# A change to a kernel

A Trainium2 kernel in Tile for eight cores. Each change is traced through the code before it is run; then its result is given, and at the end why.

## The inputs

From the reference program:

~~~python
D_MODEL = 1024
BATCH = 1
SEQ = 512
DEPTH = 2
HEAD_DIM = 64
N_HEADS_TOTAL = D_MODEL // HEAD_DIM
N_HEADS_A = N_HEADS_TOTAL // 4
N_HEADS_B = N_HEADS_TOTAL // 4
N_HEADS_C = N_HEADS_TOTAL // 2
N_KV_C = N_HEADS_C // 4
N_IDX_HEADS = 4
IDX_DIM = HEAD_DIM
TOPK_MAX = 256
WINDOW = 128
BLOCK = 128
ROPE_THETA = 10000.0
NORM_EPS = 1e-6
MIX_WIDTH = N_HEADS_TOTAL * HEAD_DIM
D_FF = -(-8 * D_MODEL // (3 * 256)) * 256
_COLS = (N_HEADS_A * HEAD_DIM, HEAD_DIM, HEAD_DIM,
         N_IDX_HEADS * IDX_DIM, IDX_DIM, N_IDX_HEADS,
         N_HEADS_B * HEAD_DIM, N_HEADS_B * HEAD_DIM, N_HEADS_B * HEAD_DIM,
         N_HEADS_C * HEAD_DIM, N_KV_C * HEAD_DIM, N_KV_C * HEAD_DIM)
IN_COLS = sum(_COLS)
kernel_name = "hymba_style_dsa_stickbreak_swa_hybrid"
_drawn_inputs = setup_float32
def setup_float32(seed: int = 0) -> dict:
    key = jax.random.key(0)
    ks = jax.random.split(key, 20)
    f = jnp.float32
    D = D_MODEL
    def nrm(k, shape, scale):
        return jax.random.normal(k, shape, f) * scale
    def gain(k, shape):
        return 1.0 + 0.02 * jax.random.normal(k, shape, f)
    return {
        "x": nrm(ks[0], (BATCH, SEQ, D), 1.0),
        "c": nrm(ks[1], (BATCH, D), 1.0),
        "ln1": gain(ks[2], (DEPTH, D)),
        "ln2": gain(ks[3], (DEPTH, D)),
        "w_mod": nrm(ks[4], (DEPTH, D, 6 * D), 0.5 * D ** -0.5),
        "b_mod": nrm(ks[5], (DEPTH, 6 * D), 0.02),
        "w_in": nrm(ks[6], (DEPTH, D, IN_COLS), D ** -0.5),
        "qn_a": gain(ks[7], (DEPTH, HEAD_DIM)),
        "kn_a": gain(ks[8], (DEPTH, HEAD_DIM)),
        "qn_c": gain(ks[9], (DEPTH, HEAD_DIM)),
        "kn_c": gain(ks[10], (DEPTH, HEAD_DIM)),
        "sinks": nrm(ks[11], (DEPTH, N_HEADS_C), 0.5),
        "g_out": gain(ks[12], (DEPTH, N_HEADS_TOTAL, HEAD_DIM)),
        "w_o": nrm(ks[13], (DEPTH, MIX_WIDTH, D), MIX_WIDTH ** -0.5),
        "w_gate": nrm(ks[14], (DEPTH, D, D_FF), D ** -0.5),
        "w_up": nrm(ks[15], (DEPTH, D, D_FF), D ** -0.5),
        "w_down": nrm(ks[16], (DEPTH, D_FF, D), D_FF ** -0.5),
    }
def setup_float32(seed=0):
    import zlib
    import numpy as np
    out = dict(_drawn_inputs(seed))
    spreads = {}
    factors = {'ln1': 4.147,
     'ln2': 6.673,
     'qn_a': 8.0,
     'kn_a': 8.0,
     'qn_c': 8.0,
     'kn_c': 8.0,
     'sinks': 26.856,
     'g_out': 6.208}
    for name, (base, spread) in spreads.items():
        noise = np.random.default_rng([zlib.crc32(name.encode()), seed]).standard_normal(out[name].shape)
        drawn = base * np.exp(spread * noise) if base else spread * noise
        out[name] = __import__('jax').numpy.asarray(drawn.astype(out[name].dtype))
    for name, factor in factors.items():
        out[name] = (out[name] * factor).astype(out[name].dtype)
    return out
def setup_inputs():
    return {k: jnp.asarray(v).astype(jnp.bfloat16) for k, v in setup_float32(0).items()}
~~~

## The kernel

This version passes the check below. Parts that the changes do not touch are left out, as marked.

~~~python
import numpy as np
import ml_dtypes
import concourse.bass as bass
from concourse import mybir
F32 = mybir.dt.float32
F32R = mybir.dt.float32r
F16 = mybir.dt.float16
BF16 = mybir.dt.bfloat16
ACT = mybir.ActivationFunctionType
ALU = mybir.AluOpType
AX = mybir.AxisListType
GROUPS = [list(range(8))]
ALL8 = ("core_a", "core_b", "hbm")
NEG = -1.0e30
EPS = 1e-6
L = 512
T = 64
IN_COLS = 2244
def input_shard_spec():
    return {
        "x": (None, ALL8, None),
        "c": (None, ALL8),
        "w_mod": (None, ALL8, None),
        "w_gate": (None, None, ALL8),
        "w_up": (None, None, ALL8),
        "w_down": (None, ALL8, None),
    }
# ... lines 28 to 71 left out
def kernel(tc, ins, outs):
    nc = tc.nc
    V, S, G, PE, SP = nc.vector, nc.scalar, nc.gpsimd, nc.tensor, nc.sync
    tab = {k: nc.inline_tensor(v, name="tab_" + k) for k, v in _tables().items()}
    S.preload_act_table_set("natural_log_exp_and_others")
    with tc.sbuf_pool(name="const", bufs=1) as cp, tc.sbuf_pool(name="wts", bufs=1) as wp, \
            tc.sbuf_pool(name="work", bufs=1) as kp, tc.psum_pool(name="ps", bufs=1) as pp, \
            tc.tile_pool(name="dram", bufs=1, space=bass.MemoryType.DRAM) as dp, \
            tc.manual_schedule():
        def ps(i):
            return pp.tile([128, 512], F32, tag=f"bank{i}", name=f"bank{i}")
        def w(shape, dt, name, bufs=1):
            return kp.tile(shape, dt, tag=name, name=name, bufs=bufs)
        def after(inst, dep):
            tc.add_manual_dep(inst.ins if hasattr(inst, "ins") else inst, dep, mybir.DependencyInfo(mybir.DependencyClass.Sync, mybir.DependencyReason.DATA))
        def mid(ap, n):
            return ap.unsqueeze(1).to_broadcast([ap.shape[0], n, ap.shape[1]])
        def bc(ap, n):
            return ap.unsqueeze(2).to_broadcast([ap.shape[0], ap.shape[1], n])
        ccol = cp.tile([128, 1], BF16, name="ccol")
        SP.dma_start(out=ccol[:], in_=ins["c"].rearrange("a (p o) -> p (a o)", o=1), allow_slow_non_contiguous=True)
        wm = [wp.tile([128, 6144], BF16, tag="wm", name="wm"), None]
        SP.dma_start(out=wm[0][:, 0:2048], in_=ins["w_mod"][0, :, 0:2048])
        xrow = cp.tile([64, 1024], BF16, name="xrow")
        SP.dma_start(out=xrow[:], in_=ins["x"][0])
        cb = cp.tile([128, 5, 128], BF16, name="cb")
        SP.dma_start(out=cb[:], in_=tab["cb"][:, :, :])
        vrow = cp.tile([128, 128], BF16, name="vrow")
        SP.dma_start(out=vrow[0:96], in_=ins["b_mod"].rearrange("l (t p) -> (l t) p", p=128))
        SP.dma_start(out=vrow[96:112], in_=ins["ln1"].rearrange("l (t p) -> (l t) p", p=128))
        SP.dma_start(out=vrow[112:128], in_=ins["ln2"].rearrange("l (t p) -> (l t) p", p=128))
        win = [None, None]
        def win_tile(l):
            win[l] = wp.tile([128, 8, IN_COLS], BF16, tag="win", name="win")
        def load_win(l, a, b, k0=0, k1=8):
            src = ins["w_in"][l].rearrange("(k p) c -> p k c", p=128)
            return SP.dma_start(out=win[l][:, k0:k1, a:b], in_=src[:, k0:k1, a:b])
        cf = cp.tile([128, 320], F32, name="cf")
        win_tile(0)
        idxb = cp.tile([128, 256], F32, name="idxb")
        bm = cp.tile([128, 4, T], BF16, name="bm")
        cm = cp.tile([128, 192], BF16, name="cm")
        rope = cp.tile([128, 2, T], F32, name="rope")
        grow = cp.tile([16, 128], BF16, name="grow")
        qrow = cp.tile([8, 64], BF16, name="qrow")
        srow = cp.tile([1, 16], BF16, name="srow")
        wts = {}
        def load_wo(l):
            t = wp.tile([128, 8, 1024], BF16, tag="wo", name="wo")
            src = ins["w_o"][l].rearrange("(k p) c -> p k c", p=128)
            wts["wo", l] = t
            return [SP.dma_start(out=t[:, k:k + 2, :], in_=src[:, k:k + 2, :]) for k in (2, 4, 6, 0)]
        def load_gu(l):
            for nm in ("w_gate", "w_up"):
                t = wp.tile([128, 8, 352], BF16, tag=nm, name=nm)
                src = ins[nm][l].rearrange("(k p) c -> p k c", p=128)
                wts[nm, l] = t
            for k in (0, 4):
                for nm in ("w_gate", "w_up"):
                    src = ins[nm][l].rearrange("(k p) c -> p k c", p=128)
                    SP.dma_start(out=wts[nm, l][:, k:k + 4], in_=src[:, k:k + 4])
        def load_wd(l):
            t = wp.tile([128, 3, 1024], BF16, tag="wd", name="wd")
            src = ins["w_down"][l]
            wts["wd", l] = t
            return [SP.dma_start(out=t[:, 0:2, :], in_=src[0:256].rearrange("(k p) c -> p k c", p=128)),
                    SP.dma_start(out=t[0:96, 2, :], in_=src[256:352])]
        def load_ffn(l):
            load_gu(l)
            load_wd(l)
        identb = cb[:, 0, :]
        ntri, nones = cb[:, 1, :], cb[:, 2, :]
        esel = [cb[:, 3, :], cb[:, 4, :]]
        perm, pair, identf = cf[:, 0:128], cf[:, 128:192], cf[:, 192:320]
        onesD = cp.tile([128, 128], F32R, name="onesD")
        V.memset(onesD[:].bitcast(F32), 1.0 / 1024)
        blkC = cp.tile([128, 128], F32R, name="blkC")
        V.memset(blkC[:].bitcast(F32), 0.0)
        V.memset(blkC[0:64, 0:64].bitcast(F32), 1.0 / 64)
        V.memset(blkC[64:128, 64:128].bitcast(F32), 1.0 / 64)
        blk2 = cp.tile([128, 2], F32, name="blk2")
        V.memset(blk2[:], 0.0)
        V.memset(blk2[0:64, 0:1], 1.0 / 64)
        V.memset(blk2[64:128, 1:2], 1.0 / 64)
        zrow = cp.tile([1, 512], BF16, name="zrow")
        V.memset(zrow[:], 0.0)
        onerow = cp.tile([1, 128], BF16, name="onerow")
        V.memset(onerow[:], 1.0)
        onesb = cp.tile([128, 128], BF16, name="onesb")
        V.memset(onesb[:], 1.0 / 1024)
        epsc = cp.tile([128, 1], F32, name="epsc")
        V.memset(epsc[:], EPS)
        vdram = dp.tile([640, 448], F16, name="vdram")
        zpad = cp.tile([128, 448], F16, name="zpad")
        G.memset(zpad[:], 0.0)
        kcall = cp.tile([128, 10, T], F32, name="kcall")
        G.memset(kcall[:, 0:2, :], 0.0)
        pidg = nc.gpsimd.partition_id()
        wz = cp.tile([128, 512], BF16, name="wz")
        G.memset(wz[:], 0.0)
        def warm(n, bank):
            p = ps(bank)
            for _ in range(n):
                PE.matmul(p[:], lhsT=wz[:, 0:128], rhs=wz[:], start=True, stop=True)
        warm(5, 5)
        ce = w([128, 1], F32, "ce")
        S.activation(ce[:], ccol[:], ACT.Exp, scale=-1.0)
        for i, nm in enumerate(("qn_a", "kn_a", "qn_c", "kn_c")):
            S.dma_start(out=qrow[2 * i:2 * i + 2, :], in_=ins[nm][:, :])
        S.dma_start(out=grow[:], in_=ins["g_out"].rearrange("l (t a) d -> (l t) (a d)", a=2))
        S.dma_start(out=srow[:], in_=ins["sinks"].rearrange("(o l) h -> o (l h)", o=1))
        V.tensor_scalar(ce[:], ce[:], 1.0, None, ALU.add)
        V.reciprocal(ce[:], ce[:])
        cact = w([128, 1], F32, "cact")
        V.tensor_tensor(cact[:], ce[:], ccol[:], ALU.mult)
        chl = cp.tile([128, 2], F16, name="chl")
        V.tensor_copy(chl[:, 0:1], cact[:])
        V.tensor_tensor(chl[:, 1:2], cact[:], chl[:, 0:1], ALU.subtract)
        modT = cp.tile([128, 96], F32, name="modT")
        bvT = cp.tile([128, 128], F32, name="bvT")
        gT = cp.tile([128, 16], F32, name="gT")
        qgT = cp.tile([128, 16], F32, name="qgT")
        sinkb = cp.tile([128, 2, 4], F32, name="sinkb")
        nsinkb = cp.tile([128, 2, 4], F32, name="nsinkb")
        gp = cp.tile([128, 2, 2, 8], F32, name="gp")
        parta = cp.tile([128, 16], F32, name="parta")
        malla = cp.tile([128, 8, 16], F32, name="malla")
        partb = [cp.tile([128, 32], F32, name="partb0"), cp.tile([128, 48], F32, name="partb1")]
        mallb = [cp.tile([128, 8, 32], F32, name="mallb0"), cp.tile([128, 8, 48], F32, name="mallb1")]
        def mod_mm(l, ts, bank):
            p = ps(bank)
            for i, t in enumerate(ts):
                PE.matmul(p[:, 2 * i:2 * i + 2], lhsT=wm[l][:, t * 128:(t + 1) * 128], rhs=chl[:], start=True, stop=True)
            return p
        def mod_part(l, ts, part, c0, bank):
            n = len(ts)
            p = mod_mm(l, ts, bank)
            return V.tensor_reduce(part[:, c0:c0 + n], p[:, 0:2 * n].rearrange("p (n h) -> p n h", h=2), AX.X, ALU.add)
        def mod_fin_g(l, p, n, part):
            pc = w([128, 2 * n], F32, f"modpc{l}")
            S.copy(pc[:], p[:, 0:2 * n])
            return G.tensor_tensor(part[:], pc[:, 0::2], pc[:, 1::2], ALU.add)
        def mod_reduce(al, o, n, eng):
            eng.tensor_reduce(modT[:, o:o + n], al[:].rearrange("p r n -> p n r"), AX.X, ALU.add)
            eng.tensor_tensor(modT[:, o:o + n], modT[:, o:o + n], bvT[:, o:o + n], ALU.add)
        def modcol(l, chunk):
            return modT[:, l * 48 + chunk * 8: l * 48 + chunk * 8 + 8]
        def prep_gp(l, j, eng):
            eng.scalar_tensor_tensor(gp[:, l, j, :], modcol(l, 1 if j == 0 else 4), 1.0,
                                     bvT[:, 96 + j * 16 + l * 8:][:, 0:8], ALU.add, ALU.mult)
        def rsqrt(out, src):
            S.activation(out, src, ACT.Ln, bias=epsc[:])
            S.activation(out, out, ACT.Exp, scale=-0.5)
# ... lines 225 to 232 left out
        pid = nc.sync.partition_id()
        SP.dma_start(out=rope[:], in_=tab["rope"][bass.ds(pid, 1), :, :].rearrange("a p (c t) -> (a p) c t", c=2))
        SP.dma_start(out=cf[:], in_=tab["cf"][:, :])
        load_win(0, 0, 384)
        load_win(0, 1988, 2116)
        SP.dma_start(out=idxb[:], in_=tab["idxb"][bass.ds(pid, 1), :, :].rearrange("a p c -> (a p) c"))
        SP.dma_start(out=vdram[0:128, :], in_=zpad[:])
        px = [ps(6), ps(7)]
        for k in range(8):
# ... lines 242 to 245 left out
        def xview(t, half):
            return t[:, 4 * half:4 * half + 4, :]
        def norm_stats(xs, bank, exact, hook=None):
            rs = w([128, T], F32, "rs")
            p = ps(bank)
# ... lines 251 to 270 left out
        sq = w([128, 8, T], F32R, "sq")
        pn0 = ps(2)
        for half in range(2):
# ... lines 274 to 279 left out
        qd = cp.tile([8, 2, 128], BF16, name="qd")
        G.tensor_copy(qd[:, 0, :].rearrange("r (a d) -> r a d", a=2), mid(qrow[:], 2))
        for a in range(2):
            G.tensor_copy(qd[:, 1, a * 64:(a + 1) * 64].rearrange("r (h d) -> r h d", h=2),
                          qrow[:].rearrange("r (h d) -> r h d", h=2)[:, ::-1, :])
        for i in range(2):
            PE.matmul(pgn[:, 32 + 8 * i:40 + 8 * i], lhsT=qd[:, i, :], rhs=identb[0:8, 0:8], start=True, stop=True)
        warm(10, 5)
        rs = w([128, T], F32, "rs")
        V.tensor_reduce(rs[:], pn0[:, 0:4 * T].rearrange("p (k t) -> p t k", t=T), AX.X, ALU.add)
        rsqrt(rs[:], rs[:])
        S.copy(gT[:], pgn[:, 0:16])
        S.copy(qgT[:], pgn[:, 32:48])
        mod_reduce(malla, 0, 16, V)
        prep_gp(0, 0, V)
        nt = w([128, 8, T], F32, "nt")
        for half in range(2):
# ... lines 297 to 299 left out
        def tables(l):
            ct = cp.tile([128, 2, 4, T], F32, name=f"ctab{l}")
            cq = cp.tile([128, 2, T], F32, name=f"cqtab{l}")
            for cs in range(2):
                def gcol(i):
                    return qgT[:, 8 * cs + 2 * i + l: 8 * cs + 2 * i + l + 1]
                G.tensor_scalar(ct[:, cs, 0, :], rope[:, cs, :], gcol(1), None, ALU.mult)
                G.tensor_scalar(ct[:, cs, 1, :], rope[:, cs, :], gcol(3), None, ALU.mult)
                G.tensor_scalar(ct[:, cs, 2, :], rope[:, cs, :], gcol(0), 0.125, ALU.mult, ALU.mult)
                G.tensor_copy(ct[:, cs, 3, :], ct[:, cs, 2, :])
                G.tensor_scalar(cq[:, cs, :], rope[:, cs, :], gcol(2), 0.125, ALU.mult, ALU.mult)
            return ct, cq
# ... lines 312 to 317 left out
        lo, hi = slice(0, 64), slice(64, 128)
        hsplit = [slice(0, 4), slice(4, 8)]
        for l in range(2):
            W = win[l]
# ... lines 322 to 344 left out
            ctA, ctC = tabs[l]
            def proj(out, off, m, pair_h=True, ks=range(8)):
                hs = (hh, hl) if pair_h else (hh,)
                for k in ks:
                    for h in hs:
                        PE.matmul(out, lhsT=W[:, k, off:off + m], rhs=h[:, k, :],
                                  start=(k == 0 and h is hh), stop=(k == 7 and h is hs[-1]))
            def proj1(out, off, m, h):
                for k in range(8):
                    PE.matmul(out, lhsT=W[:, k, off:off + m], rhs=h[:, k, :],
                              start=(k == 0 and h is hh), stop=(k == 7 and h is hl))
# ... lines 356 to 369 left out
            iki = cc.remote_dma_broadcast_einops(kiall[:], ki1[:], remote_sem=ski, repeat="R p t -> S p R t")
            cc.wait_inc(ski, iki, acquire=[kiall[:]])
            if l == 0:
                d = load_win(0, 708, 1476)
                after(d, lastki.ins.name)
                SP.dma_start(out=bm[:], in_=tab["bm"][bass.ds(pid, 1), :, :].rearrange("a p (k t) -> (a p) k t", k=4))
                SP.dma_start(out=cm[:], in_=tab["cm"][bass.ds(pid, 1), :, :].rearrange("a p c -> (a p) c"))
                load_win(0, 1476, 1988)
                load_win(0, 2116, 2244)
                SP.dma_start(out=wm[0][:, 2048:6144], in_=ins["w_mod"][0, :, 2048:6144])
            proj(pI2[:, 64:128], 512, 128)
            S.copy(rawi[:, 1:3, :].rearrange("p a t -> p (a t)"), pI2[:, 0:128])
            pW = ps(5)
            for k in range(8):
# ... lines 384 to 432 left out
            cc.wait_inc(skc, ikc, acquire=[kcall[:, 2:10, :]])
            ika = cc.remote_dma_broadcast_einops(kaall[:], ka1[:], remote_sem=ska, repeat="R p t -> S p R t")
            cc.wait_inc(ska, ika, acquire=[kaall[:]])
            pS = ps(5)
            def pairsum(i):
                for kh in range(2):
                    PE.matmul(pS[kh * 64:(kh + 1) * 64, 0:256], lhsT=pairw[:, i, :], rhs=rel[i][:, kh * 256:(kh + 1) * 256],
                              start=(i == 0), stop=(i == 1))
# ... lines 441 to 446 left out
            def topk(a, b):
                for i in range(a, b):
                    cur = sc if i == 0 else tkw
                    V.max(top[:, 8 * i:8 * i + 8], cur[:])
                    if i < 15:
                        V.match_replace(tkw[:], top[:, 8 * i:8 * i + 8], cur[:], -3.0e38)
# ... lines 453 to 473 left out
            G.tensor_tensor(t3a[:], t3a[:], t1a[:], ALU.add)
            qa = w([64, 4, T], F32, "qa")
            for a, half in ((0, lo), (1, hi)):
                G.tensor_tensor(qa[:, a::2, :], t3a[half], rna[half], ALU.mult)
            cround = 15 if l == 0 else 12
            topk(0, cround)
            proj(pB[:, 64:128], 964 + 128, 128, False)
            kb = w([128, 2, T], F16, "kb")
            S.copy(kb[:].rearrange("p a t -> p (a t)"), pB[:, 0:128])
            ikb = cc.remote_dma_broadcast_einops(kball[:], kb[:], remote_sem=skb, repeat="R p i t -> S p i R t")
            cc.wait_inc(skb, ikb, acquire=[kball[:]])
            pV = ps(1)
            v16 = w([64, 448], F16, "v16")
            qb = w([128, 2, T], F16, "qb")
            def proj_v(parts):
                for a, b, off in parts:
                    for k in range(8):
                        PE.matmul(pV[0:64, a:b], lhsT=hh[:, k, :], rhs=W[:, k, off:off + b - a],
                                  start=(k == 0), stop=(k == 7))
            def proj_qb():
                proj(pB[:, 128:192], 708, 128, False)
                proj(pB[:, 192:256], 708 + 128, 128, False)
                S.mul(qb[:].rearrange("p a t -> p (a t)"), pB[:, 128:256], 0.125)
            pC = ps(7)
            rawc = w([128, 4 * T], F32, "rawc")
            sqc = w([128, 4 * T], F32, "sqc")
            proj_qb()
            for i in range(4):
                proj(pC[:, i * T:(i + 1) * T], 1476 + 128 * i, 128)
            S.copy(rawc[:], pC[:, 0:4 * T])
            S.activation(sqc[:], pC[:, 0:4 * T], ACT.Square)
            proj_v(((64, 320, 1220),))
            pRc, pNc = ps(6), ps(5)
            PE.matmul(pRc[:, 0:4 * T], lhsT=perm, rhs=rawc[:], start=True, stop=True)
            for tt in range(2):
                for u in range(4):
                    PE.matmul(pNc[tt * 64:(tt + 1) * 64, u:u + 1], lhsT=sqc[:, u * T:(u + 1) * T], rhs=blk2[:, tt:tt + 1],
                              start=True, stop=True)
            rawp = w([128, 4 * T], F32, "rawp")
            S.copy(rawp[:], pRc[:, 0:4 * T])
            rnc = w([128, 4], F32, "rnc")
            rsqrt(rnc[:], pNc[:, 0:4])
# ... lines 516 to 519 left out
            r4 = lambda t_: t_[:].rearrange("p (a t) -> p a t", t=T)
            G.tensor_tensor(t1c[:], r4(rawc), mid(ctC[:, 0], 4), ALU.mult)
            G.tensor_tensor(t3c[:], r4(rawp), mid(ctC[:, 1], 4), ALU.mult)
            qc = w([128, 4, T], F32, "qc")
            for g, dst in ((0, lo), (1, hi)):
                for a, half in ((0, lo), (1, hi)):
                    G.tensor_tensor(qc[dst, a::2, :], t3c[half, 2 * g:2 * g + 2, :], t1c[half, 2 * g:2 * g + 2, :], ALU.add)
            iv = cc.remote_dma_broadcast_einops(vdram[128:640, :], v16[:], remote_sem=sv, repeat="R t c -> S (R t) c")
            cc.wait_inc(sv, iv, acquire=[vdram[128:640, :]])
            if l == 0:
# ... lines 530 to 534 left out
            G.tensor_copy(kcw[:], kcall[:].rearrange("p r t -> p (r t)")[:, bass.ds(pidg * 64, 192)])
            vall = w([128, 4, 320], F16, "vall")
            SP.dma_start(out=vall[:], in_=vdram[128:640, 0:320].rearrange("(k p) c -> p k c", p=128))
            vcw = w([128, 2, 128], F16, "vcw")
            SP.dma_start(out=vcw[:, 0, :], in_=vdram[bass.ds(pid * 64, 128), 320:448])
            SP.dma_start(out=vcw[0:64, 1, :], in_=vdram[bass.ds(pid * 64 + 128, 64), 320:448])
            if l == 0:
                load_wo(0)
# ... lines 543 to 559 left out
            for a in range(2):
                az = w([128, 512], F32, "az", 2)
                S.activation(az[:], zp[a][:], ACT.Abs)
                S.activation(r16[:, a, :], zp[a][:], ACT.Relu)
                S.activation(az[:], az[:], ACT.Exp, scale=-1.0)
                S.activation(l16[:, a, :], az[:], ACT.Ln, bias=1.0)
            pA = [ps(2), ps(4)]
            kaf = kaall[:].rearrange("p r t -> p (r t)")
            for i in range(2):
                PE.matmul(pA[i][:], lhsT=qa[:, 2 * i:2 * i + 2, :].rearrange("p a t -> p (a t)"), rhs=kaf,
                          start=True, stop=False, skip_group_check=True)
            pCs = [ps(6), ps(7)]
            for g in range(2):
                PE.matmul(pCs[g][:, 0:384], lhsT=identb, rhs=mid(cm[:], 2), start=True, stop=False, skip_group_check=True)
            for g, pr_ in ((0, lo), (1, hi)):
                for j in range(2):
# ... lines 576 to 582 left out
            V.tensor_tensor(nm[:], nm[:], nsinkb[:, l, :], ALU.min)
            topk(cround, 16)
            es = w([128, 4], F32, "esC")
            G.tensor_tensor(es[:], sinkb[:, l, :], nm[:], ALU.add)
            den = w([128, 4], F32, "denC")
            P16 = w([128, 4, 192], F16, "P16")
            for t in range(4):
                S.activation(P16[:, t, :], pCs[t // 2][:, (t % 2) * 192:(t % 2) * 192 + 192], ACT.Exp,
                             bias=nm[:, t:t + 1], scale=rnc[:, t:t + 1], accum_out=den[:, t:t + 1])
            S.activation(es[:], es[:], ACT.Exp)
            rdC = w([128, 4], F32, "rdC")
            G.tensor_tensor(rdC[:], den[:], es[:], ALU.add)
            S.activation(rdC[:], rdC[:], ACT.Ln)
            S.activation(rdC[:], rdC[:], ACT.Exp, scale=-1.0)
            dgC = w([128, 4, 128], F16, "dgC")
            for t in range(4):
                if t % 2:
                    S.mul(dgC[:, t, :], identb, rdC[:, t:t + 1])
                else:
                    G.tensor_scalar(dgC[:, t, :], identb, rdC[:, t:t + 1], None, ALU.mult)
            a16 = w([128, 2, 512], F16, "a16")
            for a in range(2):
                for kt in range(3, -1, -1):
                    o = kt * 128
                    for i in range(3, kt - 1, -1):
# ... lines 608 to 611 left out
            if l == 0:
                wm[1] = wp.tile([128, 6144], BF16, tag="wm", name="wm")
                after(SP.dma_start(out=wm[1][:], in_=ins["w_mod"][1]), dmod.ins.name)
                load_gu(0)
            o16 = w([128, 8, T], F16, "o16")
            def onorm(p, k0, nk, name, bank, eng):
                n = nk * T
                sq = w([128, n], F32R, "osq" + name)
                S.activation(sq[:], p[:, 0:n], ACT.Square)
                pn = ps(bank)
                PE.matmul(pn[:, 0:n], lhsT=blkC[:], rhs=sq[:], start=True, stop=True)
                rn = w([128, n], F32, "orn" + name)
                if eng is G:
                    oc = w([128, n], F32, "oc" + name)
                    S.copy(oc[:], p[:, 0:n])
                rsqrt(rn[:], pn[:, 0:n])
                if eng is G:
                    G.tensor_tensor(oc[:], oc[:], rn[:], ALU.mult)
                    G.tensor_tensor(o16[:, k0:k0 + nk, :], oc[:].rearrange("p (k t) -> p k t", t=T),
                                    bc(gT[:, l * 8 + k0:l * 8 + k0 + nk], T), ALU.mult)
                    return
                for k in range(nk):
                    eng.scalar_tensor_tensor(o16[:, k0 + k, :], p[:, k * T:(k + 1) * T], gT[:, l * 8 + k0 + k:l * 8 + k0 + k + 1],
                                             rn[:, k * T:(k + 1) * T], ALU.mult, ALU.mult)
            pOB = ps(1)
            for h in (0, 2, 1, 3):
                pr_ = slice((h % 2) * 64, (h % 2) * 64 + 64)
                for kt in range(4):
                    PE.matmul(pOB[pr_, (h // 2) * T:(h // 2 + 1) * T], lhsT=vall[:, kt, 64 + 64 * h:128 + 64 * h],
                              rhs=a16[:, h % 2, kt * 128 + (h // 2) * 64:kt * 128 + (h // 2) * 64 + 64], start=(kt == 0), stop=(kt == 3))
            pT1, pT2 = ps(0), ps(3)
            for t in range(4):
                PE.matmul(pT1[:, t * 128:(t + 1) * 128], lhsT=P16[:, t, 0:128], rhs=dgC[:, t, :], start=True, stop=True)
            for t in range(4):
                PE.matmul(pT2[0:64, t * 128:(t + 1) * 128], lhsT=P16[:, t, 128:192], rhs=dgC[:, t, :], start=True, stop=True)
            PT1 = w([128, 4, 128], F16, "PT1")
            PT2 = w([64, 4, 128], F16, "PT2")
            S.copy(PT1[:].rearrange("p a b -> p (a b)"), pT1[:])
            S.copy(PT2[:].rearrange("p a b -> p (a b)"), pT2[0:64, :])
            bt = w([128, 128], F32, "bt")
            V.tensor_copy(bt[lo], top[64:128, ::-1])
            V.tensor_copy(bt[hi], top[0:64, ::-1])
            V.scalar_tensor_tensor(bt[:], bt[:], -1.0e29, top[:], ALU.max, ALU.max)
            thr = w([128, 1], F32, "thr")
            V.tensor_reduce(thr[:], bt[:], AX.X, ALU.min)
            selm = w([128, 256], BF16, "selm")
            V.tensor_scalar(selm[:], sc[:], thr[:], NEG, ALU.is_lt, ALU.mult)
            mA = w([128, 2], F32, "mA")
            denA = w([128, 2], F32, "denA")
            rdA = w([128, 2], F32, "rdA")
            PA = [w([128, 512], F16, f"PA{i}") for i in range(2)]
            PT = [w([128, 4, 128], F16, f"PTA{i}") for i in range(2)]
            dg = [w([128, 128], F16, f"dgA{i}") for i in range(2)]
            for i in range(2):
                for kh in range(2):
                    PE.matmul(pA[i][:, kh * 256:(kh + 1) * 256], lhsT=esel[kh], rhs=selm[:], start=False, stop=True, skip_group_check=True)
            onorm(pOB, 2, 2, "b", 5, G)
            for i in range(2):
                V.tensor_reduce(mA[:, i:i + 1], pA[i][:], AX.X, ALU.max, negate=True)
            for i in range(2):
                S.activation(PA[i][:], pA[i][:], ACT.Exp, bias=mA[:, i:i + 1], scale=1.0, accum_out=denA[:, i:i + 1])
            pOC = ps(6)
            for tt in range(2):
                for g in range(2):
                    pr_ = slice(tt * 64, tt * 64 + 64)
                    o = pOC[pr_, 2 * g * T:2 * (g + 1) * T]
                    PE.matmul(o, lhsT=vcw[:, 0, g * 64:(g + 1) * 64], rhs=PT1[:, 2 * g:2 * g + 2, pr_], start=True, stop=False)
                    PE.matmul(o, lhsT=vcw[0:64, 1, g * 64:(g + 1) * 64], rhs=PT2[:, 2 * g:2 * g + 2, pr_], start=False, stop=True)
            onorm(pOC, 4, 4, "c", 7, G)
            wo = wts["wo", l]
            pts = []
            for i in range(2):
                V.reciprocal(rdA[:, i:i + 1], denA[:, i:i + 1])
                V.tensor_scalar(dg[i][:], identb, rdA[:, i:i + 1], None, ALU.mult)
                pt = ps((0, 3)[i])
                for kt in range(4):
                    PE.matmul(pt[:, kt * 128:(kt + 1) * 128], lhsT=PA[i][:, kt * 128:(kt + 1) * 128], rhs=dg[i][:], start=True, stop=True)
                pts.append(pt)
            py = [ps(6), ps(7)]
            for hf in range(2):
                PE.matmul(py[hf][:, 0:4 * T], lhsT=zrow[:, 0:128], rhs=zrow[:, 0:4 * T], start=True, stop=False, skip_group_check=True)
            def wo_bc(ks):
                for k in ks:
                    for m in range(8):
                        PE.matmul(py[m // 4][:, (m % 4) * T:(m % 4 + 1) * T], lhsT=wo[:, k, m * 128:(m + 1) * 128], rhs=o16[:, k, :],
                                  start=False, stop=False, skip_group_check=True)
            wo_bc((2, 3))
            V.tensor_copy(PT[0][:].rearrange("p a b -> p (a b)"), pts[0][:])
            S.copy(PT[1][:].rearrange("p a b -> p (a b)"), pts[1][:])
            pOA = ps(1)
            for i in range(2):
                for a in range(2):
                    pr_ = slice(a * 64, a * 64 + 64)
                    for kt in range(4):
                        PE.matmul(pOA[pr_, i * T:(i + 1) * T], lhsT=vall[:, kt, 0:64], rhs=PT[i][:, kt, a * 64:(a + 1) * 64],
                                  start=(kt == 0), stop=(kt == 3))
            if l == 0:
                mod_reduce(mallb[0], 16, 32, V)
            prep_gp(l, 1, V)
            wo_bc(range(4, 8))
            onorm(pOA, 0, 2, "a", 5, V)
            for hf in range(2):
                for m in range(4):
                    for k in range(2):
# ... lines 716 to 735 left out
            for i, hf in enumerate(hsplit):
                V.tensor_tensor(h32[:, hf], xg[:, hf], mid(rs[:], 4), ALU.mult)
                dh2 = V.tensor_tensor(h2[:, hf], h32[:, hf], bc(modcol(l, 3), T)[:, hf], ALU.add)
                inc = cc.remote_dma_broadcast_einops(h2all[:, :, hf, :], h2[:, hf, :], remote_sem=s2[i], repeat="R p k t -> S p R k t")
                cc.wait_inc(s2[i], inc, acquire=[h2all[:, :, hf, :]])
            if l == 0:
                mod_fin_g(1, mod_mm(1, range(48), 6), 48, partb[1])
# ... lines 743 to 782 left out
            def down(p, m, js):
                for j in js:
                    n = sz[j]
                    PE.matmul(p[:], lhsT=wd[0:n, j, m * 128:(m + 1) * 128], rhs=act[0:n, j, :], start=(j == 0), stop=(j == 2))
            last_evac = [None]
            def evac(p, m):
                src = p[:].rearrange("p (s t) -> p s t", t=T)
                g2 = modcol(l, 5)[:, m:m + 1]
                if m % 2 == 0:
                    S.activation(ys[:, :, m, :], src, ACT.Copy, scale=g2)
                else:
                    last_evac[0] = V.tensor_scalar(ys[:, :, m, :], src, g2, None, ALU.mult).ins.name
                    sl = slice(m - 1, m + 1)
                    inc = cc.remote_dma_broadcast_einops(yr[:, :, sl, :], ys[:, :, sl, :], remote_sem=sy[m // 2],
                                                         rearrange="R p S m t -> S p R m t")
                    cc.wait_inc(sy[m // 2], inc, acquire=[yr[:, :, sl, :]])
# ... lines 799 to 822 left out
                def mid_hook(i):
                    V.tensor_tensor(xg[:, hsplit[i]], xs[i].rearrange("p (k t) -> p k t", t=T), bc(gp[:, 1, 0, :], T)[:, hsplit[i]], ALU.mult)
# ... lines 825 to 829 left out
        oall = wp.tile([64, 8, 1024], BF16, tag="win", name="win")
        ccO = tc.collective(replica_groups=GROUPS, shared_outs=[oall[:]], sems=2)
        cc = ccO.__enter__()
        so = cc.sems
        for half in range(2):
# ... lines 835 to 844 left out
        for half in range(2):
# ... lines 846 to 848 left out
~~~

## The check

Each version is built for the chip and then run in the instruction-level simulator with its race detector on. The run must end, and the outputs must be finite and agree with the reference within bounds. A version can fail by a data race, a semaphore race, a deadlock, NaN or inf, wrong values, a read of memory that it has not written, or a refusal by the build. The simulator fills memory that was never written with NaN and refuses most reads of bytes that still belong to an earlier tile. Tile gives a tile its slot at its first write; tiles of one tag take their slots in the order in which the code first writes them, while other ready work may be reordered; a deadlock over slots is found when the kernel is built.

## Change 1, to the kernel above

~~~diff
--- before.py
+++ after.py
@@ -115,6 +115,10 @@
         grow = cp.tile([16, 128], BF16, name="grow")
         qrow = cp.tile([8, 64], BF16, name="qrow")
         srow = cp.tile([1, 16], BF16, name="srow")
+        for i, nm in enumerate(("qn_a", "kn_a", "qn_c", "kn_c")):
+            SP.dma_start(out=qrow[2 * i:2 * i + 2, :], in_=ins[nm][:, :])
+        SP.dma_start(out=grow[:], in_=ins["g_out"].rearrange("l (t a) d -> (l t) (a d)", a=2))
+        SP.dma_start(out=srow[:], in_=ins["sinks"].rearrange("(o l) h -> o (l h)", o=1))
         wts = {}
         def load_wo(l):
             t = wp.tile([128, 8, 1024], BF16, tag="wo", name="wo")
@@ -143,12 +147,23 @@
         ntri, nones = cb[:, 1, :], cb[:, 2, :]
         esel = [cb[:, 3, :], cb[:, 4, :]]
         perm, pair, identf = cf[:, 0:128], cf[:, 128:192], cf[:, 192:320]
+        wz = cp.tile([128, 512], BF16, name="wz")
+        V.memset(wz[:], 0.0)
         onesD = cp.tile([128, 128], F32R, name="onesD")
         V.memset(onesD[:].bitcast(F32), 1.0 / 1024)
         blkC = cp.tile([128, 128], F32R, name="blkC")
         V.memset(blkC[:].bitcast(F32), 0.0)
         V.memset(blkC[0:64, 0:64].bitcast(F32), 1.0 / 64)
         V.memset(blkC[64:128, 64:128].bitcast(F32), 1.0 / 64)
+        blkE = cp.tile([128, 128], F32R, name="blkE")
+        G.memset(blkE[:].bitcast(F32), 0.0)
+        G.memset(blkE[0:64, 0:64].bitcast(F32), EPS / 64)
+        G.memset(blkE[64:128, 64:128].bitcast(F32), EPS / 64)
+        ones16 = cp.tile([128, 64], F16, name="ones16")
+        G.memset(ones16[:], 1.0)
+        ident16 = cp.tile([128, 128], F16, name="ident16")
+        vcw = cp.tile([128, 2, 128], F16, name="vcw")
+        G.memset(vcw[64:65, 1, :], 0.0)
         blk2 = cp.tile([128, 2], F32, name="blk2")
         V.memset(blk2[:], 0.0)
         V.memset(blk2[0:64, 0:1], 1.0 / 64)
@@ -167,19 +182,13 @@
         kcall = cp.tile([128, 10, T], F32, name="kcall")
         G.memset(kcall[:, 0:2, :], 0.0)
         pidg = nc.gpsimd.partition_id()
-        wz = cp.tile([128, 512], BF16, name="wz")
-        G.memset(wz[:], 0.0)
         def warm(n, bank):
             p = ps(bank)
             for _ in range(n):
                 PE.matmul(p[:], lhsT=wz[:, 0:128], rhs=wz[:], start=True, stop=True)
-        warm(5, 5)
+        warm(7, 5)
         ce = w([128, 1], F32, "ce")
         S.activation(ce[:], ccol[:], ACT.Exp, scale=-1.0)
-        for i, nm in enumerate(("qn_a", "kn_a", "qn_c", "kn_c")):
-            S.dma_start(out=qrow[2 * i:2 * i + 2, :], in_=ins[nm][:, :])
-        S.dma_start(out=grow[:], in_=ins["g_out"].rearrange("l (t a) d -> (l t) (a d)", a=2))
-        S.dma_start(out=srow[:], in_=ins["sinks"].rearrange("(o l) h -> o (l h)", o=1))
         V.tensor_scalar(ce[:], ce[:], 1.0, None, ALU.add)
         V.reciprocal(ce[:], ce[:])
         cact = w([128, 1], F32, "cact")
@@ -193,6 +202,7 @@
         qgT = cp.tile([128, 16], F32, name="qgT")
         sinkb = cp.tile([128, 2, 4], F32, name="sinkb")
         nsinkb = cp.tile([128, 2, 4], F32, name="nsinkb")
+        G.tensor_copy(ident16[:], identb)
         gp = cp.tile([128, 2, 2, 8], F32, name="gp")
         parta = cp.tile([128, 16], F32, name="parta")
         malla = cp.tile([128, 8, 16], F32, name="malla")
@@ -234,7 +244,6 @@
         SP.dma_start(out=rope[:], in_=tab["rope"][bass.ds(pid, 1), :, :].rearrange("a p (c t) -> (a p) c t", c=2))
         SP.dma_start(out=cf[:], in_=tab["cf"][:, :])
         load_win(0, 0, 384)
-        load_win(0, 1988, 2116)
         SP.dma_start(out=idxb[:], in_=tab["idxb"][bass.ds(pid, 1), :, :].rearrange("a p c -> (a p) c"))
         SP.dma_start(out=vdram[0:128, :], in_=zpad[:])
         px = [ps(6), ps(7)]
@@ -284,7 +293,7 @@
                           qrow[:].rearrange("r (h d) -> r h d", h=2)[:, ::-1, :])
         for i in range(2):
             PE.matmul(pgn[:, 32 + 8 * i:40 + 8 * i], lhsT=qd[:, i, :], rhs=identb[0:8, 0:8], start=True, stop=True)
-        warm(10, 5)
+        warm(6, 5)
         rs = w([128, T], F32, "rs")
         V.tensor_reduce(rs[:], pn0[:, 0:4 * T].rearrange("p (k t) -> p t k", t=T), AX.X, ALU.add)
         rsqrt(rs[:], rs[:])
@@ -370,13 +379,11 @@
             iki = cc.remote_dma_broadcast_einops(kiall[:], ki1[:], remote_sem=ski, repeat="R p t -> S p R t")
             cc.wait_inc(ski, iki, acquire=[kiall[:]])
             if l == 0:
-                d = load_win(0, 708, 1476)
-                after(d, lastki.ins.name)
+                after(load_win(0, 1988, 2244), lastki.ins.name)
+                load_win(0, 708, 1220)
                 SP.dma_start(out=bm[:], in_=tab["bm"][bass.ds(pid, 1), :, :].rearrange("a p (k t) -> (a p) k t", k=4))
                 SP.dma_start(out=cm[:], in_=tab["cm"][bass.ds(pid, 1), :, :].rearrange("a p c -> (a p) c"))
                 load_win(0, 1476, 1988)
-                load_win(0, 2116, 2244)
-                SP.dma_start(out=wm[0][:, 2048:6144], in_=ins["w_mod"][0, :, 2048:6144])
             proj(pI2[:, 64:128], 512, 128)
             S.copy(rawi[:, 1:3, :].rearrange("p a t -> p (a t)"), pI2[:, 0:128])
             pW = ps(5)
@@ -433,6 +440,8 @@
             cc.wait_inc(skc, ikc, acquire=[kcall[:, 2:10, :]])
             ika = cc.remote_dma_broadcast_einops(kaall[:], ka1[:], remote_sem=ska, repeat="R p t -> S p R t")
             cc.wait_inc(ska, ika, acquire=[kaall[:]])
+            if l == 0:
+                after(load_win(0, 1220, 1476), dka.ins.name)
             pS = ps(5)
             def pairsum(i):
                 for kh in range(2):
@@ -475,11 +484,13 @@
             qa = w([64, 4, T], F32, "qa")
             for a, half in ((0, lo), (1, hi)):
                 G.tensor_tensor(qa[:, a::2, :], t3a[half], rna[half], ALU.mult)
-            cround = 15 if l == 0 else 12
+            cround = 13
             topk(0, cround)
             proj(pB[:, 64:128], 964 + 128, 128, False)
             kb = w([128, 2, T], F16, "kb")
-            S.copy(kb[:].rearrange("p a t -> p (a t)"), pB[:, 0:128])
+            dkb = S.copy(kb[:].rearrange("p a t -> p (a t)"), pB[:, 0:128])
+            if l == 0:
+                after(SP.dma_start(out=wm[0][:, 2048:6144], in_=ins["w_mod"][0, :, 2048:6144]), dkb.ins.name)
             ikb = cc.remote_dma_broadcast_einops(kball[:], kb[:], remote_sem=skb, repeat="R p i t -> S p i R t")
             cc.wait_inc(skb, ikb, acquire=[kball[:]])
             pV = ps(1)
@@ -494,12 +505,17 @@
                 proj(pB[:, 128:192], 708, 128, False)
                 proj(pB[:, 192:256], 708 + 128, 128, False)
                 S.mul(qb[:].rearrange("p a t -> p (a t)"), pB[:, 128:256], 0.125)
+            def projc(out, i):
+                for k in range(8):
+                    wv_ = W[:, k, 1476:1988].rearrange("p (g u d) -> p g u d", g=2, u=4)[:, :, i, :]
+                    for h in (hh, hl):
+                        PE.matmul(out, lhsT=wv_, rhs=h[:, k, :], start=(k == 0 and h is hh), stop=(k == 7 and h is hl))
             pC = ps(7)
             rawc = w([128, 4 * T], F32, "rawc")
             sqc = w([128, 4 * T], F32, "sqc")
             proj_qb()
             for i in range(4):
-                proj(pC[:, i * T:(i + 1) * T], 1476 + 128 * i, 128)
+                projc(pC[:, i * T:(i + 1) * T], i)
             S.copy(rawc[:], pC[:, 0:4 * T])
             S.activation(sqc[:], pC[:, 0:4 * T], ACT.Square)
             proj_v(((64, 320, 1220),))
@@ -507,7 +523,7 @@
             PE.matmul(pRc[:, 0:4 * T], lhsT=perm, rhs=rawc[:], start=True, stop=True)
             for tt in range(2):
                 for u in range(4):
-                    PE.matmul(pNc[tt * 64:(tt + 1) * 64, u:u + 1], lhsT=sqc[:, u * T:(u + 1) * T], rhs=blk2[:, tt:tt + 1],
+                    PE.matmul(pNc[tt * 64:(tt + 1) * 64, u:u + 1], lhsT=sqc[:, (2 * (u % 2) + tt) * T:(2 * (u % 2) + tt + 1) * T], rhs=blk2[:, u // 2:u // 2 + 1],
                               start=True, stop=True)
             rawp = w([128, 4 * T], F32, "rawp")
             S.copy(rawp[:], pRc[:, 0:4 * T])
@@ -521,9 +537,7 @@
             G.tensor_tensor(t1c[:], r4(rawc), mid(ctC[:, 0], 4), ALU.mult)
             G.tensor_tensor(t3c[:], r4(rawp), mid(ctC[:, 1], 4), ALU.mult)
             qc = w([128, 4, T], F32, "qc")
-            for g, dst in ((0, lo), (1, hi)):
-                for a, half in ((0, lo), (1, hi)):
-                    G.tensor_tensor(qc[dst, a::2, :], t3c[half, 2 * g:2 * g + 2, :], t1c[half, 2 * g:2 * g + 2, :], ALU.add)
+            G.tensor_tensor(qc[:], t3c[:], t1c[:], ALU.add)
             iv = cc.remote_dma_broadcast_einops(vdram[128:640, :], v16[:], remote_sem=sv, repeat="R t c -> S (R t) c")
             cc.wait_inc(sv, iv, acquire=[vdram[128:640, :]])
             if l == 0:
@@ -535,7 +549,6 @@
             G.tensor_copy(kcw[:], kcall[:].rearrange("p r t -> p (r t)")[:, bass.ds(pidg * 64, 192)])
             vall = w([128, 4, 320], F16, "vall")
             SP.dma_start(out=vall[:], in_=vdram[128:640, 0:320].rearrange("(k p) c -> p k c", p=128))
-            vcw = w([128, 2, 128], F16, "vcw")
             SP.dma_start(out=vcw[:, 0, :], in_=vdram[bass.ds(pid * 64, 128), 320:448])
             SP.dma_start(out=vcw[0:64, 1, :], in_=vdram[bass.ds(pid * 64 + 128, 64), 320:448])
             if l == 0:
@@ -563,11 +576,6 @@
                 S.activation(r16[:, a, :], zp[a][:], ACT.Relu)
                 S.activation(az[:], az[:], ACT.Exp, scale=-1.0)
                 S.activation(l16[:, a, :], az[:], ACT.Ln, bias=1.0)
-            pA = [ps(2), ps(4)]
-            kaf = kaall[:].rearrange("p r t -> p (r t)")
-            for i in range(2):
-                PE.matmul(pA[i][:], lhsT=qa[:, 2 * i:2 * i + 2, :].rearrange("p a t -> p (a t)"), rhs=kaf,
-                          start=True, stop=False, skip_group_check=True)
             pCs = [ps(6), ps(7)]
             for g in range(2):
                 PE.matmul(pCs[g][:, 0:384], lhsT=identb, rhs=mid(cm[:], 2), start=True, stop=False, skip_group_check=True)
@@ -584,22 +592,11 @@
             topk(cround, 16)
             es = w([128, 4], F32, "esC")
             G.tensor_tensor(es[:], sinkb[:, l, :], nm[:], ALU.add)
-            den = w([128, 4], F32, "denC")
-            P16 = w([128, 4, 192], F16, "P16")
+            P16 = w([128, 4, 193], F16, "P16")
             for t in range(4):
-                S.activation(P16[:, t, :], pCs[t // 2][:, (t % 2) * 192:(t % 2) * 192 + 192], ACT.Exp,
-                             bias=nm[:, t:t + 1], scale=rnc[:, t:t + 1], accum_out=den[:, t:t + 1])
-            S.activation(es[:], es[:], ACT.Exp)
-            rdC = w([128, 4], F32, "rdC")
-            G.tensor_tensor(rdC[:], den[:], es[:], ALU.add)
-            S.activation(rdC[:], rdC[:], ACT.Ln)
-            S.activation(rdC[:], rdC[:], ACT.Exp, scale=-1.0)
-            dgC = w([128, 4, 128], F16, "dgC")
-            for t in range(4):
-                if t % 2:
-                    S.mul(dgC[:, t, :], identb, rdC[:, t:t + 1])
-                else:
-                    G.tensor_scalar(dgC[:, t, :], identb, rdC[:, t:t + 1], None, ALU.mult)
+                S.activation(P16[:, t, 0:192], pCs[t // 2][:, (t % 2) * 192:(t % 2) * 192 + 192], ACT.Exp,
+                             bias=nm[:, t:t + 1], scale=rnc[:, t:t + 1])
+            S.activation(P16[:, :, 192], es[:], ACT.Exp)
             a16 = w([128, 2, 512], F16, "a16")
             for a in range(2):
                 for kt in range(3, -1, -1):
@@ -614,17 +611,21 @@
                 after(SP.dma_start(out=wm[1][:], in_=ins["w_mod"][1]), dmod.ins.name)
                 load_gu(0)
             o16 = w([128, 8, T], F16, "o16")
-            def onorm(p, k0, nk, name, bank, eng):
+            def onorm(p, k0, nk, name, bank, eng, den):
                 n = nk * T
-                sq = w([128, n], F32R, "osq" + name)
-                S.activation(sq[:], p[:, 0:n], ACT.Square)
+                n2 = 2 * n if den else n
+                sq = w([128, n2], F32R, "osq" + name)
+                S.activation(sq[:], p[:, 0:n2], ACT.Square)
                 pn = ps(bank)
-                PE.matmul(pn[:, 0:n], lhsT=blkC[:], rhs=sq[:], start=True, stop=True)
+                PE.matmul(pn[:, 0:n], lhsT=blkC[:], rhs=sq[:, 0:n], start=True, stop=not den)
+                if den:
+                    PE.matmul(pn[:, 0:n], lhsT=blkE[:], rhs=sq[:, n:n2], start=False, stop=True)
                 rn = w([128, n], F32, "orn" + name)
                 if eng is G:
                     oc = w([128, n], F32, "oc" + name)
                     S.copy(oc[:], p[:, 0:n])
-                rsqrt(rn[:], pn[:, 0:n])
+                S.activation(rn[:], pn[:, 0:n], ACT.Ln, bias=0.0 if den else epsc[:])
+                S.activation(rn[:], rn[:], ACT.Exp, scale=-0.5)
                 if eng is G:
                     G.tensor_tensor(oc[:], oc[:], rn[:], ALU.mult)
                     G.tensor_tensor(o16[:, k0:k0 + nk, :], oc[:].rearrange("p (k t) -> p k t", t=T),
@@ -639,15 +640,42 @@
                 for kt in range(4):
                     PE.matmul(pOB[pr_, (h // 2) * T:(h // 2 + 1) * T], lhsT=vall[:, kt, 64 + 64 * h:128 + 64 * h],
                               rhs=a16[:, h % 2, kt * 128 + (h // 2) * 64:kt * 128 + (h // 2) * 64 + 64], start=(kt == 0), stop=(kt == 3))
+            onorm(pOB, 2, 2, "b", 5, G, False)
             pT1, pT2 = ps(0), ps(3)
             for t in range(4):
-                PE.matmul(pT1[:, t * 128:(t + 1) * 128], lhsT=P16[:, t, 0:128], rhs=dgC[:, t, :], start=True, stop=True)
+                PE.matmul(pT1[:, t * 128:(t + 1) * 128], lhsT=P16[:, t, 0:128], rhs=ident16[:], start=True, stop=True)
             for t in range(4):
-                PE.matmul(pT2[0:64, t * 128:(t + 1) * 128], lhsT=P16[:, t, 128:192], rhs=dgC[:, t, :], start=True, stop=True)
+                PE.matmul(pT2[0:65, t * 128:(t + 1) * 128], lhsT=P16[:, t, 128:193], rhs=ident16[:], start=True, stop=True)
             PT1 = w([128, 4, 128], F16, "PT1")
-            PT2 = w([64, 4, 128], F16, "PT2")
+            PT2 = w([65, 4, 128], F16, "PT2")
             S.copy(PT1[:].rearrange("p a b -> p (a b)"), pT1[:])
-            S.copy(PT2[:].rearrange("p a b -> p (a b)"), pT2[0:64, :])
+            S.copy(PT2[:].rearrange("p a b -> p (a b)"), pT2[0:65, :])
+            pOC = ps(6)
+            for tt in range(2):
+                pr_ = slice(tt * 64, tt * 64 + 64)
+                for g in range(2):
+                    o = pOC[pr_, 2 * g * T:2 * (g + 1) * T]
+                    PE.matmul(o, lhsT=vcw[:, 0, g * 64:(g + 1) * 64], rhs=PT1[:, 2 * g:2 * g + 2, pr_], start=True, stop=False)
+                    PE.matmul(o, lhsT=vcw[0:65, 1, g * 64:(g + 1) * 64], rhs=PT2[:, 2 * g:2 * g + 2, pr_], start=False, stop=True)
+                o = pOC[pr_, 4 * T:8 * T]
+                PE.matmul(o, lhsT=ones16[:], rhs=PT1[:, :, pr_], start=True, stop=False)
+                PE.matmul(o, lhsT=ones16[0:65, :], rhs=PT2[:, :, pr_], start=False, stop=True)
+            onorm(pOC, 4, 4, "c", 7, G, True)
+            pA = [ps(2), ps(4)]
+            kaf = kaall[:].rearrange("p r t -> p (r t)")
+            for i in range(2):
+                PE.matmul(pA[i][:], lhsT=qa[:, 2 * i:2 * i + 2, :].rearrange("p a t -> p (a t)"), rhs=kaf,
+                          start=True, stop=False, skip_group_check=True)
+            py = [ps(6), ps(7)]
+            wo = wts["wo", l]
+            for hf in range(2):
+                PE.matmul(py[hf][:, 0:4 * T], lhsT=zrow[:, 0:128], rhs=zrow[:, 0:4 * T], start=True, stop=False, skip_group_check=True)
+            def wo_bc(ks):
+                for m in range(8):
+                    for k in ks:
+                        PE.matmul(py[m // 4][:, (m % 4) * T:(m % 4 + 1) * T], lhsT=wo[:, k, m * 128:(m + 1) * 128], rhs=o16[:, k, :],
+                                  start=False, stop=False, skip_group_check=True)
+            wo_bc(range(2, 8))
             bt = w([128, 128], F32, "bt")
             V.tensor_copy(bt[lo], top[64:128, ::-1])
             V.tensor_copy(bt[hi], top[0:64, ::-1])
@@ -657,59 +685,35 @@
             selm = w([128, 256], BF16, "selm")
             V.tensor_scalar(selm[:], sc[:], thr[:], NEG, ALU.is_lt, ALU.mult)
             mA = w([128, 2], F32, "mA")
-            denA = w([128, 2], F32, "denA")
-            rdA = w([128, 2], F32, "rdA")
             PA = [w([128, 512], F16, f"PA{i}") for i in range(2)]
             PT = [w([128, 4, 128], F16, f"PTA{i}") for i in range(2)]
-            dg = [w([128, 128], F16, f"dgA{i}") for i in range(2)]
             for i in range(2):
                 for kh in range(2):
                     PE.matmul(pA[i][:, kh * 256:(kh + 1) * 256], lhsT=esel[kh], rhs=selm[:], start=False, stop=True, skip_group_check=True)
-            onorm(pOB, 2, 2, "b", 5, G)
             for i in range(2):
                 V.tensor_reduce(mA[:, i:i + 1], pA[i][:], AX.X, ALU.max, negate=True)
             for i in range(2):
-                S.activation(PA[i][:], pA[i][:], ACT.Exp, bias=mA[:, i:i + 1], scale=1.0, accum_out=denA[:, i:i + 1])
-            pOC = ps(6)
-            for tt in range(2):
-                for g in range(2):
-                    pr_ = slice(tt * 64, tt * 64 + 64)
-                    o = pOC[pr_, 2 * g * T:2 * (g + 1) * T]
-                    PE.matmul(o, lhsT=vcw[:, 0, g * 64:(g + 1) * 64], rhs=PT1[:, 2 * g:2 * g + 2, pr_], start=True, stop=False)
-                    PE.matmul(o, lhsT=vcw[0:64, 1, g * 64:(g + 1) * 64], rhs=PT2[:, 2 * g:2 * g + 2, pr_], start=False, stop=True)
-            onorm(pOC, 4, 4, "c", 7, G)
-            wo = wts["wo", l]
+                S.activation(PA[i][:], pA[i][:], ACT.Exp, bias=mA[:, i:i + 1], scale=1.0)
             pts = []
             for i in range(2):
-                V.reciprocal(rdA[:, i:i + 1], denA[:, i:i + 1])
-                V.tensor_scalar(dg[i][:], identb, rdA[:, i:i + 1], None, ALU.mult)
                 pt = ps((0, 3)[i])
                 for kt in range(4):
-                    PE.matmul(pt[:, kt * 128:(kt + 1) * 128], lhsT=PA[i][:, kt * 128:(kt + 1) * 128], rhs=dg[i][:], start=True, stop=True)
+                    PE.matmul(pt[:, kt * 128:(kt + 1) * 128], lhsT=PA[i][:, kt * 128:(kt + 1) * 128], rhs=ident16[:], start=True, stop=True)
                 pts.append(pt)
-            py = [ps(6), ps(7)]
-            for hf in range(2):
-                PE.matmul(py[hf][:, 0:4 * T], lhsT=zrow[:, 0:128], rhs=zrow[:, 0:4 * T], start=True, stop=False, skip_group_check=True)
-            def wo_bc(ks):
-                for k in ks:
-                    for m in range(8):
-                        PE.matmul(py[m // 4][:, (m % 4) * T:(m % 4 + 1) * T], lhsT=wo[:, k, m * 128:(m + 1) * 128], rhs=o16[:, k, :],
-                                  start=False, stop=False, skip_group_check=True)
-            wo_bc((2, 3))
             V.tensor_copy(PT[0][:].rearrange("p a b -> p (a b)"), pts[0][:])
             S.copy(PT[1][:].rearrange("p a b -> p (a b)"), pts[1][:])
             pOA = ps(1)
             for i in range(2):
                 for a in range(2):
                     pr_ = slice(a * 64, a * 64 + 64)
-                    for kt in range(4):
-                        PE.matmul(pOA[pr_, i * T:(i + 1) * T], lhsT=vall[:, kt, 0:64], rhs=PT[i][:, kt, a * 64:(a + 1) * 64],
-                                  start=(kt == 0), stop=(kt == 3))
+                    for lhs, c0 in ((None, 0), (ones16, 2 * T)):
+                        for kt in range(4):
+                            PE.matmul(pOA[pr_, c0 + i * T:c0 + (i + 1) * T], lhsT=vall[:, kt, 0:64] if lhs is None else lhs[:],
+                                      rhs=PT[i][:, kt, a * 64:(a + 1) * 64], start=(kt == 0), stop=(kt == 3))
             if l == 0:
                 mod_reduce(mallb[0], 16, 32, V)
             prep_gp(l, 1, V)
-            wo_bc(range(4, 8))
-            onorm(pOA, 0, 2, "a", 5, V)
+            onorm(pOA, 0, 2, "a", 5, V, True)
             for hf in range(2):
                 for m in range(4):
                     for k in range(2):
~~~

### Trace

1. Hunks in order.
 - Gain, sink and g_out loads move from the ACT queue to SP.
 - `wz` is now zeroed by V. New const tiles are `blkE`, `ones16`, `ident16` and `vcw` (moved out of the work pool; row 64 of plane 1 is zeroed). `warm` counts change on bank 5.
 - Loads are re-timed: 1988:2244 after `lastki`, 708:1220, 1220:1476 after `dka`, and `wm[0][:, 2048:6144]` after `dkb`.
 - `cround` becomes 13.
 - `projc`, the `pNc` operands and `qc` get a new head order.
 - `pA` (banks 2, 4) moves behind `pOC`.
 - `P16` widens to 193 columns with the sink in column 192; the `dgC` and `dg` normalisation disappears.
 - `onorm` gains `den`; `PT2` has 65 rows; `pOC` fills 512 columns; `pOA` fills 256.
 - `wo_bc` takes k 2..7 at once, m outermost.

2. Loads on SP. Are `qrow`, `grow` and `srow` written before they are read? Their tiles are allocated just above the new DMAs, and the first printed reader is `G.tensor_copy(qd[:, 0, :]...)`, far below. Order between DMA and reader is a tracked dependency. `wz` is written by V before `warm(7, 5)`.

3. Column ranges. From `_COLS`, B's q, k, v start at 708, 964 and 1220, C's q at 1476, C's k at 1988 and C's v at 2116, ending at 2244. The new loads cover 708:1220, 1220:1476, 1476:1988 and 1988:2244, so nothing is dropped. In printed code, `proj(pB[:, 64:128], 964 + 128...)` reads 1092:1220, loaded earlier; `proj_v(((64, 320, 1220),))` follows the 1220 load. The C k projection is in left-out lines. It now needs its load (issued after `lastki`) to precede it in the code; the printed `ikc` wait comes well after that load, which fits, but the exact line is not visible.

4. Could the waits on SP make a cycle? SP stalls on `lastki`, then on `dka`, then on `dkb`. Each is already traced when `after` names it. `dkb` reads `pB`, whose weights 964:1220 are in a DMA issued earlier on SP. So `dkb` needs nothing queued behind its waiter. `dka` is defined in left-out lines; its use falls after the `ka1` broadcast. The second part of `wm[0]` has its printed consumer, `mod_reduce(mallb[0], ...)`, much later; the matmuls on it are left out.

5. Head order. `W[:, k, 1476:1988]` viewed as g=2, u=4, d=64 and taken at i gives shape [128, 2, 64], 128 stationary columns with an outer step of 256. Output partitions 0..63 hold head i, 64..127 hold head 4+i. Is the three-dimensional stationary operand legal? Its partition is dim 0 and later dims are element steps, the form the Trainium skill gives for an operand (SBUF page).
 The old `qc` at half g, slot 2j+a took tile 2g+j, half a, which is head 4g+2j+a. The new `qc` at half g, slot i is head 4g+i. Identical. `perm` and `ctC` treat both halves as heads, as before.

6. Norm columns. Old: row block tt, column u was tile u half tt, head 2u+tt. New: tile 2(u%2)+tt, half u//2, head 4(u//2)+2(u%2)+tt. u=0, tt=1 gives 1; u=1, tt=0 gives 2; u=3, tt=1 gives 4+2+1=7. All equal 2u+tt, so `rnc` keeps its meaning for score tile t.

7. Sink column. `P16[:, t, 0:192]` gets exponentials and `P16[:, :, 192]` gets exp(es), both [128, 4]-compatible. Row pitch 193 × 2 = 386 bytes leaves starts at multiples of 2; the SBUF page of the Trainium skill requires only element alignment, so 2-byte starts are legal. `nm` is bounded by `nsinkb`, so exp(es) ≤ 1 and fits fp16.
 The matmul of columns 128:193 writes 65 rows of `pT2`, columns t*128. The copy takes `pT2[0:65, :]`, 512 columns, all written by t=0..3. `PT2` row 64 holds the sink term.

8. `pOC`. Numerators: `vcw[0:65, 1, ...]` includes row 64. Who writes it? `G.memset(vcw[64:65, 1, :], 0.0)`; the layer DMAs write plane 0 in full and rows 0:64 of plane 1, so row 64 stays zero in layer 1 too. Thus the sink adds 0 to numerators. Denominators: `ones16[0:65, :]` sums 64 keys plus the sink; `ones16` rows 0:128 with `PT1` sum the other 128. Output `pOC[pr_, 256:512]` with rhs [128, 4, 64] is 256 columns.
 `start=True` clears has_written bits of bank 6 for its quadrants. For tt=0: g=0 starts and stops, g=1 starts and stops, then the denominator pair. No group is open when another starts, and only bits, not data, are cleared. tt=1 uses the other two quadrants.

9. `onorm` with `den`: for C n=256, n2=512; `sq` covers all of `pOC`. `blkC` gives mean(num²); `blkE`, EPS/64 over 64 identical rows, adds EPS·den². num·rsqrt(mean num² + EPS·den²) equals the old normalised output. The Ln input is positive as the row maximum or sink contributes about 1 to den. `bias=0.0` is an immediate, like the `bias=1.0` already used for Ln. `blkE` is filled through an F32 bitcast before use.
 For A, n=128: numerators in columns 0:128, denominators at 128+64i, matching `sq[:, n:n2]`. `PA` exponents are at most 0 after `mA`, so fp16 holds them unnormalised; sums are fp32 in PSUM. Call b passes `False`, keeping `epsc`; this is right if `a16` is not normalised by a denominator.

10. Bank order. Bank 6: `pCs[0]`, `pOC`, `py[0]`. Bank 7: `pCs[1]`, `pn` of c, `py[1]`. `pOC` waits for the P16 activations, which its inputs need anyway. `py[0]` waits for Square and `S.copy(oc)`; `py[1]` for the Ln. These ACT operations depend on earlier PE work only. PE then runs `pA`, `py` zeroing and `wo_bc`, which waits for G writing `o16[:, 2:8]`; G waits for ACT. ACT's `PA` exps come after that and wait for PE. No loop closes. Bank 5 for b follows `pNc`'s last read. Banks 2 and 4 are merely occupied later.

11. `py` accumulation: zrow with `start=True` sets bits over 256 columns, so all k=2..7 passes add, whatever the m/k order. `wo` is assigned before `wo_bc`; k=0,1 follow later.

12. `topk(0, 13)` then `topk(13, 16)` continues on `tkw` unchanged. Does `pA`'s later read of `kaall` and `qa` matter? Both remain before the layer's later rewriting in code order. In space, `osqc` adds 1024 bytes, `osqa` 512, the constants 896; `dgC`, `dg` free 1536. Growth is under 1 KiB, and the total cannot be formed.

13. Weighing: head mapping, denominators, row 64 and bank succession all check out on printed lines. The riskiest new access is `vcw[0:65, 1, ...]`, closed by the row-64 memset. What stays unseen is the place of the C k projection relative to its later load. The forecast is that the version passes.

Verdict before the run: it passes the check (chance of passing: 83 in 100).

### Result

The version was refused by the build.

~~~text
AssertionError: matmul: the stationary operand (lhsT) lowers to [[17952, 128], [256, 2], [1, 64]], which must be a [K, M] pattern with exactly one free dimension (got 3 dims including the partition dim); slice or rearrange lhsT so its free dims merge (the compiler back end: "RHS AP can only have one free dimension")
~~~

## Trying a fix

The message refuses a stationary operand of pattern [[17952, 128], [256, 2], [1, 64]]. 17952 is 8 × 2244, one partition row of `win`; 256 is the step from head `i` to head 4+i in `W[:, k, 1476:1988]` viewed as g=2, u=4, d=64; 64 is the head width. The change's `projc` passes this view as `lhsT`. Two blocks 256 apart cannot merge, while the build wants exactly one free dimension there, so step 5 of the trace is wrong. A repair must supply contiguous weights and still put head `i` on output rows 0:64 and head 4+i on 64:128. Two 64-column matmuls per `k` and `h` do this. Permuting the loaded columns would also touch layer 1's load, likely in left-out lines. The other new printed `lhsT` operands have one free dimension.

~~~diff
--- before.py
+++ after.py
@@ -506,9 +506,11 @@
                 proj(pB[:, 192:256], 708 + 128, 128, False)
                 S.mul(qb[:].rearrange("p a t -> p (a t)"), pB[:, 128:256], 0.125)
-            def projc(out, i):
-                for k in range(8):
-                    wv_ = W[:, k, 1476:1988].rearrange("p (g u d) -> p g u d", g=2, u=4)[:, :, i, :]
-                    for h in (hh, hl):
-                        PE.matmul(out, lhsT=wv_, rhs=h[:, k, :], start=(k == 0 and h is hh), stop=(k == 7 and h is hl))
+            def projc(p, i):
+                for g, dst in ((0, lo), (1, hi)):
+                    off = 1476 + 256 * g + 64 * i
+                    for k in range(8):
+                        for h in (hh, hl):
+                            PE.matmul(p[dst, i * T:(i + 1) * T], lhsT=W[:, k, off:off + 64], rhs=h[:, k, :],
+                                      start=(k == 0 and h is hh), stop=(k == 7 and h is hl))
             pC = ps(7)
             rawc = w([128, 4 * T], F32, "rawc")
@@ -516,5 +518,5 @@
             proj_qb()
             for i in range(4):
-                projc(pC[:, i * T:(i + 1) * T], i)
+                projc(pC, i)
             S.copy(rawc[:], pC[:, 0:4 * T])
             S.activation(sqc[:], pC[:, 0:4 * T], ACT.Square)
~~~

Each stationary operand is now 64 adjacent columns, and the offsets 1476 + 256g + 64i cover 1476:1988 once. Each accumulation group ends before the next starts, and the two halves lie in different quadrants, as in `pOB`. The head order behind `qc` and `pNc` is kept, and no space is added. The risk is a second fault hidden by the refusal: the unseen C k projection against its later load, the space total, or the 65-row operands. A pass is more likely than not. Chance of passing: 77 in 100.

The patched version passed the check.

The run confirms that 64-column operands build and that the new head order gives right values; the C k projection's load, the space total and the 65-row operands also held. It was not run on a chip. The patch cures the fault and gives up only the single 128-column matmul, so 64 matmuls become 128 in each layer. "A repair must supply contiguous weights" is too strict: one stepped free dimension satisfies the message too. The layer 1 load was a guess.

## Why change 1 failed

The rule comes from the build: outside the DoubleRow modes, a matmul's stationary operand may have one free dimension only. Outside those modes, several dims of more than one element pass only where they merge, that is, with nonzero steps, where each outer step equals the inner step times the inner count. In `wv_` the inner run is 1 × 64 and the outer step is 256, so they stay apart. A total of 128 columns does not help, and `i` only shifts the start, so all four calls would be refused.

Before the change `proj` protected these lines: its slice `W[:, k, off:off + m]` with `m` 128 is one run of adjacent columns, which held two neighbouring heads. The change wanted heads `i` and 4+`i` together, and these are not neighbours in `W`.

On a chip. The build refuses this version, so no program exists and nothing reaches a chip.

The trace in hindsight. Step 5 went wrong. It found the shape itself, "128 stationary columns with an outer step of 256", asked whether the three-dimensional operand is legal, and closed the question with the SBUF page's statement that later dims are element steps along the partition. That statement says how such dims are addressed; how many of them the build takes in a matmul's stationary operand is a separate question, and the trace did not ask it.

The printed code gave a warning short of proof. The weight slices used as lhsT there are flat, `W[:, k, off:off + m]` and `wo[:, k, m * 128:(m + 1) * 128]`, and `qa[:, 2 * i:2 * i + 2, :]` is explicitly flattened by `rearrange("p a t -> p (a t)")`. Slices that stay multi-dim, such as `PT1[:, 2 * g:2 * g + 2, pr_]`, appear in the printed matmuls outside `projc` only as rhs.

Step 13 then repeated the miss by ranking `vcw[0:65, 1, ...]` as the riskiest access and leaving `wv_` out. The head mapping of steps 5 and 6 holds: the patched version keeps it and passes.

To carry over. When a change builds a matmul's lhsT from a strided view, outside the DoubleRow modes, write out its free dims of more than one element as [step, count] pairs and check that they merge into one: with nonzero steps, each outer step must equal the inner step times the inner count. A legal addressing form or a right column total does not settle it.
